# A change to a kernel

A Trainium2 kernel in raw Bass. Each change is traced through the code before it is run; then its result is given, and at the end why.

## The inputs

From the reference program:

~~~python
D_MODEL = 1024
BATCH = 1
SEQ = 512
DEPTH = 1
GRID_W = 64
CTX_LEN = 256
FNET_DIM = 512
FNET_GROUPS = 4
FNET_GROUP_DIM = FNET_DIM // FNET_GROUPS
HG_DIM = 512
HG_HEADS = 4
HG_HEAD_DIM = HG_DIM // HG_HEADS
HG_CHUNK = 16
D_FF = 2816
CONV_K = 3
N_MOD = 6
EPS = 1e-6
OFF_FNET = 0
OFF_Q = OFF_FNET + FNET_DIM
OFF_FF = OFF_Q + HG_DIM
OFF_FB = OFF_FF + HG_DIM
OFF_I = OFF_FB + HG_DIM
OFF_G = OFF_I + HG_DIM
OFF_GA = OFF_G + HG_DIM
OFF_GB = OFF_GA + D_MODEL
IN_DIM = OFF_GB + D_MODEL
DEPTH_2 = 2
N_MIXERS = 2
RET_HEADS = 4
RET_QK_DIM = D_MODEL // RET_HEADS
RET_V_DIM = 2 * D_MODEL // RET_HEADS
RET_CHUNK = 128
DECAY_EXP_FWD = 5.0
DECAY_EXP_BWD = 5.5
ROPE_BASE = 10000.0
CONV_WIDTH = 3
FFN_HIDDEN = -(-8 * D_MODEL // (3 * 256)) * 256
N_RET_LAYERS = (DEPTH_2 + N_MIXERS - 1) // N_MIXERS
N_CONV_LAYERS = DEPTH_2 // N_MIXERS
_drawn_inputs = setup_inputs
def setup_inputs(seed=0):
    out = dict(first_inputs(seed))
    for name, value in second_inputs(seed + 1).items():
        if name != "x":
            out[name + "_2"] = value
    return out
def setup_inputs(seed=0):
    import zlib
    import numpy as np
    out = dict(_drawn_inputs(seed))
    spreads = {}
    factors = {'ctx': 8.0,
     'c_ctx': 8.0,
     'hg_lb': 8.0,
     'hg_onorm_g': 4.394,
     'ffn_conv_b': 8.0,
     'norm_mix_2': 3.888,
     'norm_ffn_2': 6.544,
     'final_norm_2': 2.698}
    for name, (base, spread) in spreads.items():
        noise = np.random.default_rng([zlib.crc32(name.encode()), seed]).standard_normal(out[name].shape)
        drawn = base * np.exp(spread * noise) if base else spread * noise
        out[name] = jnp.asarray(drawn.astype(out[name].dtype))
    for name, factor in factors.items():
        out[name] = (out[name] * factor).astype(out[name].dtype)
    return out
~~~

## The kernel

This version passes the check below. Parts that the changes do not touch are left out, as marked.

~~~python
from contextlib import ExitStack
import numpy as np
import concourse.bass as bass
from concourse import mybir
F32 = mybir.dt.float32
F32R = mybir.dt.float32r
I32 = mybir.dt.int32
ALU = mybir.AluOpType
ACT = mybir.ActivationFunctionType
P = 128
D = 1024
KT = D // P
L, LC = 512, 256
LT, LCT = L // P, LC // P
GRID = 64
ROWS = L // GRID
FF = 2816
# ... lines 18 to 24 stand in the diff
RAW = 2
AHEAD = RING - 1
B_GATES = 0
B_VAL = B_GATES + 8
# ... lines 29 to 36 stand in the diff
B_SW0 = B_RET + 16 * HEADS
B_SD0 = B_SW0 + 2 * HT
B_CIN = B_SD0 + HT
# ... lines 40 to 43 left out
COLS = {}
# ... lines 45 to 53 left out
DEC_N = DEC_W + LCT * L
ROW_C2, ROW_C, ROW_CTX2 = range(3)
FOLDED = [(0, 0, 0, 1), (0, 1, 0, 1), (1, 0, 1, 1), (1, 1, 1, 1),
# ... lines 57 to 62 stand in the diff
    def plus(self, n):
        return Block(self.at + n, self.i, self.per)
    def count(self, n=0):
        return self.at + n if self.i is None else self.i * self.per + (self.at + n)
    def loads(self):
        first = 16 * (self.at // RAW + 1)
        return first if self.i is None else self.i * (16 * self.per // RAW) + first
def program(nc, wstream, ada_kn, ada_nk, x_in, ctx1_in, ctx2_in, cols_in, crow_in, ident_in, masks_in,
            dft1_in, dft2_in, rope_in, dec_in, out):
    with ExitStack() as ctx:
        def sem(name):
            return ctx.enter_context(nc.semaphore(name))
# ... lines 75 to 81 left out
        def sb(name, shape, dt=F32, at=None):
            nbytes = 4 * int(np.prod(shape[1:]))
            return nc.alloc_sbuf_tensor_at(name, shape, dt, offset=region(nbytes) if at is None else at)
# ... lines 85 to 88 left out
        KB = 1024
        r_hx = region(32 * KB)
        hx_hi = sb("hx_hi", [P, KT, L], F32R, r_hx)
        hx_lo = sb("hx_lo", [P, KT, L], F32R, r_hx + 16 * KB)
# ... lines 93 to 99 left out
        ident = sb("ident", [P, P])
# ... lines 101 to 108 left out
        ada = sb("ada", [P, 128])
# ... lines 110 to 115 left out
        r_scr = region(12 * KB)
        r_hc = region(16 * KB)
# ... lines 118 to 125 left out
        for n, at in ((1, r_arena + 72 * KB), (2, r_hx + 16 * KB)):
# ... lines 127 to 136 left out
        r_q, r_k, r_f, r_x, r_v = (r_arena + 16 * KB * n for n in range(5))
        hq = sb("hq", [P, LT, 2, HEADS, P], F32, r_q)
        hk = sb("hk", [P, LT, 2, HEADS, P], F32, r_k)
# ... lines 140 to 151 left out
        kd_x = [sb(f"kd_x{s}", [P, HEADS, P], F32, r_scr + (4 + 2 * s) * KB) for s in range(2)]
# ... lines 153 to 157 left out
        ho = sb("ho", [P, LT, 2, HEADS, P], F32, r_f)
        yb_hi = sb("yb_hi", [P, HEADS, L], F32R, r_q)
        yb_lo = sb("yb_lo", [P, HEADS, L], F32R, r_q + 8 * KB)
# ... lines 161 to 173 stand in the diff
        hid_hi = sb("hid_hi", [P, HT, L], F32R, r_hc)
        hid_lo = sb("hid_lo", [P, HT, L], F32R, r_hc + 44 * KB)
        sgate = [sb(f"sgate{s}", [P, L], F32, r_hc + (88 + 2 * s) * KB) for s in range(2)]
        hidden = [sb(f"hidden{s}", [P, L], F32, r_hc + (92 + 2 * s) * KB) for s in range(2)]
        zpad = [[sb(f"zpad{s}{k}", [P, ROWS + 2, GRID + 2], F32, r_scr + 2656 * (2 * s + k)) for k in range(2)]
# ... lines 179 to 205 left out
        bank = [ctx.enter_context(nc.psum_tensor(f"bank{n}", [P, L], F32)) for n in range(8)]
        bx, by = bank[0:2], bank[2:4]
# ... lines 208 to 212 left out
        hi_ready, lo_ready, block_done = sem("hi_ready"), sem("lo_ready"), sem("block_done")
        x_free, y_free = sem("x_free"), sem("y_free")
        ada_in = [sem(f"ada_in{s}") for s in range(2)]
        ada_done = sem("ada_done")
        ada_cols = sem("ada_cols")
        x_landed, ctx_landed = sem("x_landed"), sem("ctx_landed")
        cols_landed, crow_landed, ident_landed = sem("cols_landed"), sem("crow_landed"), sem("ident_landed")
        dft1_landed, dft2_landed, masks_landed = sem("dft1_landed"), sem("dft2_landed"), sem("masks_landed")
# ... lines 221 to 227 left out
        f_ready, k_ready, v_ready = sem("f_ready"), sem("k_ready"), sem("v_ready")
        kc_level, kc_turned, kd_ready, s0_mm, s_ready = (
            sem("kc_level"), sem("kc_turned"), sem("kd_ready"), sem("s0_mm"), sem("s_ready"))
        gs_ready = sem("gs_ready")
        level_ready, level_mm, chunk_ready = sem("level_ready"), sem("level_mm"), sem("chunk_ready")
        k_gathered = sem("k_gathered")
        k_turned, kd_copied, upd_mm, upd_done = sem("k_turned"), sem("kd_copied"), sem("upd_mm"), sem("upd_done")
        o_mm, o_ready, osq_ready, osum_mm, ostd, orstd, on_ready, yb_f, yb_h, yb_l = (
            sem("o_mm"), sem("o_ready"), sem("osq_ready"), sem("osum_mm"), sem("ostd"), sem("orstd"),
            sem("on_ready"), sem("yb_f"), sem("yb_h"), sem("yb_l"))
        folded = sem("folded")
        pq_mm, pq_ready, ya_mm, ya_f, ya_h, ya_l = (
            sem("pq_mm"), sem("pq_ready"), sem("ya_mm"), sem("ya_f"), sem("ya_h"), sem("ya_l"))
        m_f, m_h, m_l = sem("m_f"), sem("m_h"), sem("m_l")
# ... lines 242 to 266 left out
        n1x, n2, nmx, nffn0, nmix1, nffn1, nf2 = (Norm(shared, (sq, std, std, rstd), n, n) for n in range(7))
        n1c, nmc = (Norm(norm_sems(f"norm_c{n + 1}"), (c_sq[n], c_std[n], c_std[n], c_rstd[n])) for n in range(2))
        nf1 = Norm(norm_sems("norm_f"), (f_sq, f_std, f_root, f_rstd))
        def split_hi(act, b):
            nb = b.plus(AHEAD)
            if nb.at >= N_BLOCKS:
                return
            act.wait_ge(raw_ready[nb.at % RAW], nb.loads())
            if nb.at >= RING:
                act.wait_ge(block_done, nb.count(1 - RING))
            nc.scalar.activation(w_hi[nb.at % RING][:], w_raw[nb.at % RAW][:], ACT.Copy).then_inc(hi_ready, 1)
        def split_lo(dve, b):
            nb = b.plus(AHEAD)
            if nb.at >= N_BLOCKS:
                return
            dve.wait_ge(hi_ready, nb.count(1))
            nc.vector.tensor_tensor(w_lo[nb.at % RING][:], w_raw[nb.at % RAW][:],
                                    w_hi[nb.at % RING][:].bitcast(F32), ALU.subtract).then_inc(lo_ready, 1)
        def ada_load(act, a, i=None, per=0):
            n = a if i is None else i * per + a
            if a >= 2:
                act.wait_ge(ada_done, n - 1)
            src = ada_nk[a] if i is None else ada_nk[bass.ds(n, 1)].rearrange("o p n -> (o p) n")
            act.dma_start(ada_raw[a % 2][:], src).then_inc(ada_in[a % 2], 16)
        def ada_reduce(dve, a, row, i=None, per=0, row_c=None):
            landed = 16 * (a // 2 + 1)
            dve.wait_ge(ada_in[a % 2], landed if i is None else i * (16 * per // 2) + landed)
            n = a if i is None else i * per + a
            w = ada_raw[a % 2]
            if row_c is not None:
                nc.vector.tensor_tensor_reduce(crow[:, ROW_C, :], w[:], crow[:, row_c, :], 1.0, 0.0, ALU.mult, ALU.add,
                                               ada_sum[:, 4 + a % 4:5 + a % 4])
            nc.vector.tensor_tensor_reduce(w[:], w[:], crow[:, row, :], 1.0, 0.0, ALU.mult, ALU.add,
                                           ada_sum[:, a % 4:a % 4 + 1]).then_inc(ada_done, 1)
            dve.wait_ge(ada_done, n + 1)
            bias = COLS["ada_b"] + 16 + a
            if row_c is not None:
                nc.vector.tensor_tensor(ada_c[:, a - 32:a - 31], ada_sum[:, 4 + a % 4:5 + a % 4],
                                        cols[:, bias:bias + 1], ALU.add)
            if i is None:
                dst, bcol = ada[:, a:a + 1], cols[:, bias:bias + 1]
            else:
                dst, bcol = ada[:, bass.ds(n, 1)], cols[:, bass.ds(n + (COLS["ada_b"] + 16), 1)]
            nc.vector.tensor_tensor(dst, ada_sum[:, a % 4:a % 4 + 1], bcol, ALU.add).then_inc(ada_cols, 1)
        def three(out_ap, terms, first, last):
            n = 3 * len(terms)
            at = 0
            for sh, sl, mh, ml in terms:
                for s, m in ((sh, mh), (sh, ml), (sl, mh)):
                    ins = nc.tensor.matmul(out_ap, s, m, start=first and at == 0, stop=last and at == n - 1)
                    at += 1
            return ins
        def wtile(b, t):
            s = b.at % RING
            return w_hi[s][:, t * P:(t + 1) * P], w_lo[s][:, t * P:(t + 1) * P]
# ... lines 322 to 324 left out
        def square(act, nm, j, src, n=L, scale=None):
# ... lines 326 to 329 left out
        def add_square(dve, nm, j, n=L):
# ... lines 331 to 342 left out
        def norm_root(act, nm, n, src_bank, eps=eps_col):
# ... lines 344 to 350 left out
        def norm_rec(dve, nm, n=L):
# ... lines 352 to 376 left out
        def col(name, j, n=1):
            return cols[:, COLS[name] + j:COLS[name] + j + n]
# ... lines 379 to 409 left out
        UPDATES = [(0, 0), (LT - 1, 1), (1, 0), (LT - 2, 1), (2, 0), (LT - 3, 1)]
        JX = {"turn": 0, "gates": 8, "q": 16, "merge": 28, "up": 44, "turn2": 88, "ret": 96, "sw0": 96 + 10 * HEADS - 2}
# ... lines 412 to 414 left out
        JY = {"turn": 0, "gates": 8, "merge": 16, "out": 32, "down": 40, "ret": 48,
              "sw0": 48 + 16 * HEADS}
# ... lines 417 to 422 left out
        def before(base_count, i, per):
            return base_count if i is None else i * per + base_count
# ... lines 425 to 445 left out
        def take_x(pe, job, i=None, per=0):
            if job >= 2:
                pe.wait_ge(x_free, before(job - 1, i, per))
            return bx[job % 2]
        def take_y(pe, job, i=None, per=0):
            if job >= 2:
                pe.wait_ge(y_free, before(job - 1, i, per))
            return by[job % 2]
# ... lines 454 to 506 left out
        def pair_pe(pe, nm, pair, ends=True):
# ... lines 508 to 516 left out
        def block_pe(pe, b, dst):
            pe.wait_ge(lo_ready, b.count(1))
            for k in range(KT):
                wh, wl = wtile(b, k)
                ins = three(dst[:], [(wh, wl, hx_hi[:, k, :], hx_lo[:, k, :])], k == 0, k == KT - 1)
            ins.then_inc(block_done, 1)
# ... lines 523 to 561 left out
        def _(pe):
# ... lines 563 to 596 left out
            for n in range(2, 8):
# ... lines 598 to 600 left out
                for k in range(KT):
                    wh, wl = wtile(b, k)
# ... lines 603 to 624 left out
            for d in range(2):
                for h in range(HEADS):
                    for t in range(LCT):
                        ins = nc.tensor.matmul(bank[4 + d][:, h * P:(h + 1) * P], kd_c[:, d, h, t, :],
# ... lines 629 to 634 stand in the diff
                    for c in (c0, c0 + 1):
                        pe.wait_ge(level_ready, level_step(c0, r, c) + 1)
                        if r >= 1:
                            pe.wait_ge(k_gathered, level_step(c0, r, c) - 2 * (c0 // 2) - 1)
                        for h in range(HEADS):
                            dst = bw[c % 2][:, h * P:(h + 1) * P]
                            if r == 0:
                                ins = nc.tensor.matmul(dst, ksum[c % 2][:, h, :], hq[:, c, 0, h, :],
                                                       start=True, stop=True)
                            else:
# ... lines 645 to 668 stand in the diff
                for h in range(HEADS):
# ... lines 670 to 675 stand in the diff
                    pe.wait_ge(osq_ready, c - 1)
                for h in range(HEADS):
                    dst = bw[c % 2][:, h * P:(h + 1) * P]
                    nc.tensor.matmul(dst, v_x[:, c, h * P:(h + 1) * P], att[c][:, h, :], start=True, stop=False)
# ... lines 680 to 687 left out
            def pq_pe(t):
                for gp in range(2):
                    n = 2 * t + gp
                    if n >= 2:
                        pe.wait_ge(pq_ready, n - 1)
# ... lines 693 to 695 left out
                    ins.then_inc(pq_mm, 1)
            pe.wait_ge(dft1_landed, 16)
            pe.wait_ge(folded, 6)
            for c in range(3):
# ... lines 700 to 711 stand in the diff
            for g in range(HEADS):
                if g >= 2:
                    pe.wait_ge(ya_l, g - 1)
                for n, (t, cs, at, width) in enumerate(FOLDED):
                    ins = nc.tensor.matmul(bw[g % 2][:, at * P:(at + width) * P], pq[:, t, g, cs * P:(cs + 1) * P],
# ... lines 717 to 742 stand in the diff
                return Block(B_UP + u, i, 4), take_x(pe, JX["up"] + u, i, 4)
            pair_pe(pe, n2, [up_job(None, u) for u in range(2)])
            for u in (2, 3):
                block_pe(pe, *up_job(None, u))
# ... lines 747 to 749 left out
            def context_pe(job):
                if job == 0:
                    pe.wait_ge(ctx2_landed, 16)
                if job < 4:
                    for j in (2 * job, 2 * job + 1):
                        dst = take_x(pe, JX["turn2"] + j)
# ... lines 756 to 764 left out
            def wo_pe(b0, jy, i, ready):
                for n in range(4):
                    b = Block(b0 + n, i, 16)
                    pe.wait_ge(lo_ready, b.count(1))
                    for u in range(2):
                        dst = take_y(pe, jy + 2 * n + u, i, 16)
# ... lines 771 to 882 left out
        def swiglu_act(act, w, first_block, jx, jy, ada0_at):
            with act.Fori(0, HT // 2) as i:
                for u in range(2):
# ... lines 886 to 889 left out
                    act.wait_ge(block_done, b.count(1))
                    act.wait_ge(lo_ready, b.count(AHEAD - 1))
                    nc.scalar.activation(sw[u][:], bx[(jx + u) % 2][:], ACT.Silu).then_inc(x_free, 1)
                    split_hi(act, b.plus(1))
                    if ada0_at is not None:
                        ada_load(act, ada0_at + 2 * u + 2, i, 4)
# ... lines 896 to 905 stand in the diff
        def down_act(act, first_block, job0, norms, ada_of, beside):
            ends = [tiles[-1][0].at - first_block for _, tiles in down_jobs(first_block)]
            for n in range(HT + 1):
# ... lines 909 to 911 left out
                for j in range(KT):
                    if ends[j] == n - 1:
                        act.wait_ge(y_free, job0 + j + 1)
# ... lines 915 to 917 left out
        def osqrt(act, c):
            act.wait_ge(osum_mm, c + 1)
            if c >= 1:
                act.wait_ge(orstd, c)
            nc.scalar.activation(std[:], bn[:], ACT.Sqrt, scale=1.0 / P, bias=eps_col[:]).then_inc(ostd, 1)
        @block.scalar
        def _(act):
# ... lines 925 to 958 left out
            for n in range(8):
# ... lines 960 to 966 left out
                nc.scalar.activation(sig[n % 2][:, :L], bx[n % 2][:], ACT.Sigmoid).then_inc(x_free, 1)
                nc.scalar.activation(sig[n % 2][:, L:], by[n % 2][:, :LC], ACT.Sigmoid).then_inc(y_free, 1)
                act.wait_ge(x_free, JX["gates"] + n + 1)
                nc.scalar.activation(hf[:, :, 1 - d, h, :], sig[n % 2][:, :L].rearrange("p (c t) -> p c t", c=LT),
                                     ACT.Identity, scale=oml[:, h:h + 1], bias=lb[:, h:h + 1]).then_inc(f_ready, 1)
                act.wait_ge(y_free, JY["gates"] + n + 1)
                nc.scalar.activation(fc[:, 1 - d, h, :], sig[n % 2][:, L:], ACT.Identity, scale=oml[:, h:h + 1],
# ... lines 974 to 979 stand in the diff
                nc.scalar.activation(dst, six[t][:], ACT.Copy).then_inc(v_ready, 1)
# ... lines 981 to 986 stand in the diff
                ins.then_inc(x_free, 1)
            for g in range(4):
                act.wait_ge(kc_turned, g + 1)
                nc.scalar.activation(kd_c[:, g // 2, 2 * (g % 2):2 * (g % 2) + 2, :, :].rearrange("p h t n -> p (h t n)"),
                                     bw[g % 2][:], ACT.Copy).then_inc(kd_ready, 1)
            for d in range(2):
# ... lines 993 to 1005 stand in the diff
                            if r >= 2:
                                act.wait_ge(level_mm, n - 1)
# ... lines 1008 to 1072 stand in the diff
            def conv_in(i, s, at):
                for k in range(2):
                    b = Block(B_UP + 2 * (at + s) + k, i, 4)
                    split_hi(act, b)
                    act.wait_ge(block_done, b.count(1))
# ... lines 1078 to 1081 left out
                    src = bx[k][:].rearrange("p (r c) -> p r c", r=ROWS)
                    nc.scalar.activation(zpad[s][k][:, 1:ROWS + 1, 1:GRID + 1], src, ACT.Copy)
                    nc.scalar.activation(acc[s][k][:], bx[k][:], ACT.Identity, scale=centre, bias=bias).then_inc(x_free, 1)
            def conv_out(i, s, at):
# ... lines 1086 to 1090 left out
                dst = hid_hi[:, at + s, :] if i is None else \
# ... lines 1092 to 1277 left out
        def down_dve(dve, first_block, job0, gate, norms, ada_of, beside=none):
            jobs = list(down_jobs(first_block))
            inside = 0
            for n in range(HT):
                split_lo(dve, Block(first_block + n))
                ada_of(n)
                for ct, tiles in jobs:
                    if tiles[-1][0].at == first_block + n:
                        if tiles[-1][1] == KT - 1:
                            dve.wait_ge(block_done, first_block + n + 1)
                        else:
                            inside += 1
                            dve.wait_ge(down_done[first_block], inside)
                        nc.vector.scalar_tensor_tensor(out=res[:, ct, :], in0=by[(job0 + ct) % 2][:], scalar=gate(ct),
                                                       in1=res[:, ct, :], op0=ALU.mult, op1=ALU.add)\
                            .then_inc(y_free, 1)
# ... lines 1294 to 1302 stand in the diff
                add_square(dve, nm, j - 1)
        def ybrest(dve, c):
            dve.wait_ge(yb_f, c + 1)
            dve.wait_ge(yb_h, c + 1)
            nc.vector.tensor_tensor(yb_lo[:, :, c * P:(c + 1) * P], yt[c % 2][:].rearrange("p (h n) -> p h n", h=HEADS),
                                    yb_hi[:, :, c * P:(c + 1) * P].bitcast(F32), ALU.subtract).then_inc(yb_l, 1)
        @block.vector
        def _(dve):
# ... lines 1311 to 1344 left out
            for n in range(8):
# ... lines 1346 to 1349 left out
                ada_reduce(dve, n, ROW_C)
                dve.wait_ge(f_ready, 2 * n + 2)
                nc.vector.tensor_scalar(hk[:, :, d, h, :], hf[:, :, 1 - d, h, :], -1.0, 1.0, ALU.mult, ALU.add)\
# ... lines 1353 to 1369 stand in the diff
            dve.wait_ge(s0_mm, 2)
            at = 0
            for c0 in (0, 2):
                for c in (c0, c0 + 1):
                    nc.vector.tensor_tensor(ksum[c % 2][:], hk[:, c, 0, :, :], hk[:, c, 1, :, :], ALU.add)\
# ... lines 1375 to 1382 stand in the diff
                        if r == 0:
                            nc.vector.tensor_tensor(att[c][:], src,
                                                    ident[:].rearrange("p (o n) -> p o n", o=1).to_broadcast([P, HEADS, P]),
                                                    ALU.mult)
                            nc.vector.tensor_tensor(hq[:, c], hq[:, c], hf[:, c], ALU.mult).then_inc(level_ready, 1)
# ... lines 1388 to 1402 left out
            def fold_step(n):
# ... lines 1404 to 1406 left out
                elif n == 1:
                    nc.vector.tensor_tensor(fold[1][:], q[1], q[3], ALU.add).then_inc(folded, 1)
                elif n == 2:
                    nc.vector.tensor_tensor(q[2], q[0], q[2], ALU.subtract).then_inc(folded, 1)
                elif n == 3:
                    nc.vector.tensor_tensor(q[3], q[1], q[3], ALU.subtract).then_inc(folded, 1)
                elif n == 4:
                    dve.wait_ge(folded, 4)
# ... lines 1415 to 1421 stand in the diff
                    dve.wait_ge(upd_done, n - 1)
                old = (S_ENTER_F if d == 0 else S_ENTER_B)[c]
                new = S_ENTER_F[c + 1] if d == 0 else S_ENTER_B[c - 1]
                for h in range(HEADS):
                    ins = nc.vector.scalar_tensor_tensor(out=new[:, h, :], in0=old[:, h, :],
# ... lines 1427 to 1434 stand in the diff
                dve.wait_ge(gs_ready, HEADS)
                if c >= 2:
                    dve.wait_ge(yb_l, c - 1)
                y3 = yt[c % 2][:].rearrange("p (h n) -> p h n", h=HEADS)
                nc.vector.tensor_tensor(y3, ho[:, c, 0, :, :], rstd[:].rearrange("p (h n) -> p h n", h=HEADS),
                                        ALU.mult).then_inc(on_ready, 1)
                dve.wait_ge(on_ready, c + 1)
                nc.vector.tensor_tensor(y3, y3, gs[:, :, c * P:(c + 1) * P], ALU.mult).then_inc(yb_f, 1)
                if c >= 1:
                    ybrest(dve, c - 1)
            ybrest(dve, LT - 1)
            for g in range(HEADS):
# ... lines 1447 to 1470 stand in the diff
                                               in1=cols[:, gain_at:gain_at + 8], op0=ALU.add,
# ... lines 1472 to 1478 stand in the diff
            dve.wait_ge(n2.lo, n2.tiles + KT)
            with dve.Fori(0, HT // 2) as i:
                for s in range(2):
                    dve.wait_ge(x_free, before(JX["up"] + 2 * s + 2, i, 4))
# ... lines 1483 to 1762 left out
def stream_blocks(inputs):
    def tiles(w, cols=P):
        r, n = w.shape
        return w.reshape(r // P, P, n // cols, cols).transpose(2, 1, 0, 3)
# ... lines 1767 to 1770 left out
    def rows(w):
        return w.reshape(4, 2, P, L).transpose(0, 2, 1, 3)
    def pairs(a, b):
        return np.stack([a, b], 1).reshape((-1,) + a.shape[1:])
    w_in = inputs["w_in"][0]
# ... lines 1776 to 1784 stand in the diff
    for h in range(HEADS):
        parts += [tiles(ret[:, h * 256:(h + 1) * 256]), tiles(ret[:, D + h * 256:D + (h + 1) * 256])]
        parts += outs[h - 1:h]
        gate = tiles(ret[:, 4 * D + h * L:4 * D + (h + 1) * L])
        early = 2 if h == 0 else 0
# ... lines 1790 to 1799 left out
def small_columns(inputs):
    def col(v):
        return v.reshape(-1, P).T
# ... lines 1803 to 1806 left out
    parts = [col(inputs["c"][0]), col(inputs["c_ctx"]), col(inputs["norm1_g"][0]), col(inputs["norm2_g"][0]),
# ... lines 1808 to 1824 left out
    dft2 = np.stack([c0, -s0, c2, -s2, c1, c3, -s1, -s3, -s1, s3, -c1, c3], 1)
# ... lines 1826 to 1833 left out
    scale = 256.0 ** -0.5
# ... lines 1835 to 1846 left out
    inputs = {k: np.asarray(v) for k, v in inputs.items()}
# ... lines 1848 to 1868 left out
~~~

## The check

Each version is built for the chip and then run in the instruction-level simulator with its race detector on. The run must end, and the outputs must be finite and agree with the reference within bounds. A version can fail by a data race, a semaphore race, a deadlock, NaN or inf, wrong values, a read of memory that it has not written, or a refusal by the build. The simulator fills memory that was never written with NaN and refuses most reads of bytes that still belong to an earlier tile.

## Change 1, to the kernel above

~~~diff
--- before.py
+++ after.py
@@ -18,7 +18,7 @@
 HT = FF // P
 HEADS = 4
 LEVELS = 7
-STEPS = LT * (LEVELS + 1) // 8
+STEPS = 2 * (LEVELS + 1) * LT // 2
 EPS = 1e-6
 BLK = KT * P
 RING = 4
@@ -29,8 +29,9 @@
 B_Q = B_VAL + 4
 B_FNET = B_Q + 4
 B_G = B_FNET + 4
-B_MERGE = B_G + 4
-B_OUT = B_MERGE + 24
+B_GATE = B_G + 4
+B_MERGE = B_GATE + 10
+B_OUT = B_MERGE + 14
 B_UP = B_OUT + 8
 B_DOWN = B_UP + 2 * HT
 B_RET = B_DOWN + HT
@@ -57,6 +58,15 @@
           (2, 0, 2, 2), (2, 1, 2, 2), (3, 0, 2, 2), (3, 1, 2, 2)]
 FOLDED_TABLE = [0, 1, 2, 3, 4, 6, 8, 10]
 TAPS = [(k, t) for t in range(9) if t != 4 for k in range(2)]
+MERGED = [("gate", 5, 0), ("gate", 5, 1), ("join", 0), ("gate", 6, 0), ("join", 1), ("gate", 6, 1), ("join", 2),
+          ("gate", 7, 0), ("join", 3), ("gate", 7, 1), ("join", 4), ("join", 5), ("join", 6), ("join", 7)]
+BEHIND_SCAN, BEHIND_UPDATES, BEHIND_READOUT = 110, 128, 144
+def scan_units(step):
+    return step * BEHIND_SCAN // STEPS
+def starts(lo, hi):
+    return [m for m in range(18) if lo <= KT * m < hi]
+def ends(lo, hi):
+    return [m for m in range(18) if lo < KT * (m + 1) <= hi]
 class Block:
     def __init__(self, at, i=None, per=0):
         self.at, self.i, self.per = at, i, per
@@ -161,13 +171,14 @@
         ut = sb("ut", [P, HEADS, L], F32, r_hc)
         gs = sb("gs", [P, HEADS, L], F32, r_hc + 8 * KB)
         pq = sb("pq", [P, LT, HEADS, 2 * P], F32, r_k)
-        dft2 = sb("dft2", [P, 12, P], F32, r_v + 8 * KB)
+        dft2 = sb("dft2", [P, 12, P], F32, r_v)
         fold = [sb(f"fold{s}", [P, HEADS, P], F32, r_scr + 2 * KB * s) for s in range(2)]
         ya_hi = sb("ya_hi", [P, HEADS, L], F32R, r_x)
         ya_lo = sb("ya_lo", [P, HEADS, L], F32R, r_x + 8 * KB)
         yt = [sb(f"yt{s}", [P, L], F32, r_scr + (8 + 2 * s) * KB) for s in range(2)]
-        gate_a = [sb(f"gate_a{s}", [P, L], F32, r_scr + 2 * KB * s) for s in range(2)]
-        gate_b = [sb(f"gate_b{s}", [P, L], F32, r_scr + (4 + 2 * s) * KB) for s in range(2)]
+        gate_at = [[r_f + 2 * KB, r_v + 8 * KB], [r_f + 6 * KB, r_v + 10 * KB], [r_f + 10 * KB, r_f + 14 * KB],
+                   [r_v + 12 * KB, r_v + 14 * KB]] + [[r_hc + 4 * n * KB, r_hc + (4 * n + 2) * KB] for n in range(4)]
+        gate = [[sb(f"gate{u}_{kind}", [P, L], F32, gate_at[u][kind]) for kind in range(2)] for u in range(KT)]
         mt = [sb(f"mt{s}", [P, L], F32, r_scr + (8 + 2 * s) * KB) for s in range(2)]
         m_hi = sb("m_hi", [P, KT, L], F32R, r_k)
         m_lo = sb("m_lo", [P, KT, L], F32R, r_f)
@@ -629,6 +640,20 @@
                                                v_c[:, t, h * P:(h + 1) * P], start=(t == 0), stop=(t == LCT - 1))
                 ins.then_inc(s0_mm, 1)
             pe.wait_ge(x_free, JX["q"] + 4)
+            dense_at = [0]
+            def dense_pe(upto):
+                while dense_at[0] < upto:
+                    m, k = divmod(dense_at[0], KT)
+                    b = Block(B_FNET + m)
+                    if k == 0:
+                        take_x(pe, JX["q"] + 4 + m)
+                        pe.wait_ge(lo_ready, b.count(1))
+                    wh, wl = wtile(b, k)
+                    ins = three(bx[(JX["q"] + 4 + m) % 2][:], [(wh, wl, hx_hi[:, k, :], hx_lo[:, k, :])],
+                                k == 0, k == KT - 1)
+                    if k == KT - 1:
+                        ins.then_inc(block_done, 1)
+                    dense_at[0] += 1
             step = 0
             for c0 in (0, 2):
                 for r in range(LEVELS + 1):
@@ -645,24 +670,21 @@
                                 ins = nc.tensor.matmul(dst, level_k[c % 2][:, h * P:(h + 1) * P],
                                                        pair_halves(hq, c, r - 1, h), start=True, stop=True)
                         ins.then_inc(level_mm, 1)
-                        b, part = Block(B_FNET + step // STEPS), step % STEPS
-                        if part == 0:
-                            fg = take_x(pe, JX["q"] + 4 + step // STEPS)
-                            pe.wait_ge(lo_ready, b.count(1))
-                        for k in range(part * KT // STEPS, (part + 1) * KT // STEPS):
-                            wh, wl = wtile(b, k)
-                            ins = three(fg[:], [(wh, wl, hx_hi[:, k, :], hx_lo[:, k, :])], k == 0, k == KT - 1)
-                        if part == STEPS - 1:
-                            ins.then_inc(block_done, 1)
                         step += 1
-            pe.wait_ge(x_free, JX["merge"])
-            for n, (c, d) in enumerate(UPDATES):
+                        dense_pe(scan_units(step))
+            def turn_keys(n):
+                c, d = UPDATES[n]
                 pe.wait_ge(chunk_ready, c + 1)
                 if n >= 2:
                     pe.wait_ge(kd_copied, n - 1)
                 for h in range(HEADS):
-                    ins = nc.tensor.transpose(bx[n % 2][:, h * P:(h + 1) * P], hk[:, c, d, h, :], ident[:])
+                    ins = nc.tensor.transpose(bank[4 + n % 2][:, h * P:(h + 1) * P], hk[:, c, d, h, :], ident[:])
                 ins.then_inc(k_turned, 1)
+            pe.wait_ge(s_ready, 2)
+            for n in range(2):
+                turn_keys(n)
+            for n, (c, d) in enumerate(UPDATES):
+                dense_pe(BEHIND_SCAN + (n + 1) * (BEHIND_UPDATES - BEHIND_SCAN) // len(UPDATES))
                 pe.wait_ge(kd_copied, n + 1)
                 if n >= 2:
                     pe.wait_ge(upd_done, n - 1)
@@ -670,6 +692,8 @@
                     ins = nc.tensor.matmul(by[n % 2][:, h * P:(h + 1) * P], kd_x[n % 2][:, h, :],
                                            v_x[:, c, h * P:(h + 1) * P], start=True, stop=True)
                 ins.then_inc(upd_mm, 1)
+                if n + 2 < len(UPDATES):
+                    turn_keys(n + 2)
             pe.wait_ge(upd_done, len(UPDATES))
             def o_pe(c):
                 if c >= 2:
@@ -700,12 +724,16 @@
                 o_pe(c)
             osum_pe(0)
             o_pe(3)
+            dense_pe(BEHIND_UPDATES + 5)
             osum_pe(1)
             pq_pe(0)
             osum_pe(2)
+            dense_pe(BEHIND_UPDATES + 9)
             pq_pe(1)
+            dense_pe(BEHIND_UPDATES + 13)
             osum_pe(3)
             pq_pe(2)
+            dense_pe(BEHIND_READOUT)
             pq_pe(3)
             pe.wait_ge(pq_ready, 2 * LT)
             pe.wait_ge(dft2_landed, 16)
@@ -717,26 +745,20 @@
                                            dft2[:, FOLDED_TABLE[n]:FOLDED_TABLE[n] + width, :].rearrange("p w n -> p (w n)"),
                                            start=n == 0, stop=n == len(FOLDED) - 1, skip_group_check=True)
                 ins.then_inc(ya_mm, 1)
-            with pe.Fori(0, 2) as i:
-                for u in range(4):
-                    for kind in range(2):
-                        b = Block(B_MERGE + 3 * u + kind, i, 12)
-                        dst = take_x(pe, JX["merge"] + 2 * u + kind, i, 8)
-                        pe.wait_ge(lo_ready, b.count(1))
-                        for k in range(KT):
-                            wh, wl = wtile(b, k)
-                            ins = three(dst[:], [(wh, wl, hx_hi[:, k, :], hx_lo[:, k, :])], k == 0, k == KT - 1)
-                        ins.then_inc(block_done, 1)
-                    b = Block(B_MERGE + 3 * u + 2, i, 12)
-                    pe.wait_ge(lo_ready, b.count(1))
-                    pe.wait_ge(ya_l, HEADS)
-                    pe.wait_ge(yb_l, LT)
-                    for br, (yh, yl) in enumerate(((ya_hi, ya_lo), (yb_hi, yb_lo))):
-                        dst = take_y(pe, JY["merge"] + 2 * u + br, i, 8)
-                        for k in range(HEADS):
-                            wh, wl = wtile(b, HEADS * br + k)
-                            ins = three(dst[:], [(wh, wl, yh[:, k, :], yl[:, k, :])], k == 0, k == HEADS - 1)
-                    ins.then_inc(block_done, 1)
+            for n, (what, u, *kind) in enumerate(MERGED):
+                b = Block(B_MERGE + n)
+                if what == "gate":
+                    block_pe(pe, b, take_x(pe, JX["merge"] + 2 * u + kind[0]))
+                    continue
+                pe.wait_ge(lo_ready, b.count(1))
+                pe.wait_ge(ya_l, HEADS)
+                pe.wait_ge(yb_l, LT)
+                for br, (yh, yl) in enumerate(((ya_hi, ya_lo), (yb_hi, yb_lo))):
+                    dst = take_y(pe, JY["merge"] + 2 * u + br)
+                    for k in range(HEADS):
+                        wh, wl = wtile(b, HEADS * br + k)
+                        ins = three(dst[:], [(wh, wl, yh[:, k, :], yl[:, k, :])], k == 0, k == HEADS - 1)
+                ins.then_inc(block_done, 1)
             square_pe(pe, B_OUT, JY["out"], m_hi, m_lo, m_l)
             norm_pe(pe, n2, L, bn)
             def up_job(i, u):
@@ -896,10 +918,11 @@
                     act.wait_ge(y_free, before(jy + u + 1, i, 2))
                     nc.scalar.activation(hid_hi[:, bass.ds(i * 2 + u, 1), :].rearrange("p o n -> p (o n)"), sw[u][:],
                                          ACT.Copy).then_inc(sw_h[w], 1)
-        def square_act(act, first_block, job0, nm):
+        def square_act(act, first_block, job0, nm, beside=none):
             for j in range(KT + 1):
                 if j < KT:
                     split_hi(act, Block(first_block + j))
+                    beside(j)
                 if j >= 1:
                     act.wait_ge(y_free, job0 + j)
                     square(act, nm, j - 1, res)
@@ -974,6 +997,7 @@
                                      bias=lb[:, h:h + 1]).then_inc(f_ready, 1)
             for n in range(4):
                 split_hi(act, Block(B_VAL + n))
+                ada_load(act, 9 + n)
             act.wait_ge(block_done, B_VAL + 4)
             for t in range(LT + LCT):
                 dst = v_x[:, t, :] if t < LT else v_c[:, t - LT, :]
@@ -981,6 +1005,7 @@
             for n in range(4):
                 b = Block(B_Q + n)
                 split_hi(act, b)
+                ada_load(act, 13 + n)
                 act.wait_ge(block_done, b.count(1))
                 for d in range(2):
                     ins = nc.scalar.activation(hq[:, :, d, n, :], bx[n % 2][:].rearrange("p (c t) -> p c t", c=LT), ACT.Silu)
@@ -993,13 +1018,25 @@
                 act.wait_ge(s0_mm, d + 1)
                 nc.scalar.activation(s_init[:, d, :, :].rearrange("p h n -> p (h n)"), bank[4 + d][:], ACT.Copy)\
                     .then_inc(s_ready, 1)
+            def dense_out(m):
+                src = bx[(JX["q"] + 4 + m) % 2]
+                act.wait_ge(block_done, B_FNET + m + 1)
+                if m < HEADS:
+                    nc.scalar.activation(ut[:, m, :], src[:], ACT.Copy).then_inc(x_free, 1)
+                elif m < 2 * HEADS:
+                    nc.scalar.activation(gs[:, m - HEADS, :], src[:], ACT.Silu).then_inc(x_free, 1)
+                else:
+                    u, kind = divmod(m - 2 * HEADS, 2)
+                    nc.scalar.activation(gate[u][kind][:], src[:], ACT.Sigmoid).then_inc(x_free, 1)
+            def gain_gs(h):
+                act.wait_ge(x_free, JX["q"] + 4 + HEADS + h + 1)
+                nc.scalar.activation(gs[:, h, :], gs[:, h, :], ACT.Copy, scale=col("onorm", h)).then_inc(gs_ready, 1)
             step = 0
             for c0 in (0, 2):
                 for r in range(LEVELS + 1):
                     for c in (c0, c0 + 1):
-                        fg, h = step // STEPS, step // STEPS % HEADS
-                        if step % STEPS == 0:
-                            split_hi(act, Block(B_FNET + fg))
+                        for m in starts(scan_units(step), scan_units(step + 1)):
+                            split_hi(act, Block(B_FNET + m))
                         if r >= 1:
                             n = level_step(c0, r, c)
                             act.wait_ge(level_ready, n + 1)
@@ -1008,65 +1045,82 @@
                             nc.scalar.activation(level_k[c % 2][:].rearrange(
                                 "p (b h i) -> p b h i", h=2, i=1 << (r - 1)), pair_halves(hk, c, r - 1), ACT.Copy)\
                                 .then_inc(k_gathered, 1)
-                        if step % STEPS == STEPS - 1:
-                            act.wait_ge(block_done, B_FNET + fg + 1)
-                            if fg < HEADS:
-                                nc.scalar.activation(ut[:, h, :], bx[fg % 2][:], ACT.Copy).then_inc(x_free, 1)
-                            else:
-                                nc.scalar.activation(gs[:, h, :], bx[fg % 2][:], ACT.Silu).then_inc(x_free, 1)
+                        if step >= 1:
+                            for m in ends(scan_units(step - 1), scan_units(step)):
+                                dense_out(m)
+                                if m in range(HEADS + 1, 2 * HEADS + 1):
+                                    gain_gs(m - HEADS - 1)
                         step += 1
-            act.wait_ge(x_free, JX["merge"])
-            for h in range(HEADS):
-                nc.scalar.activation(gs[:, h, :], gs[:, h, :], ACT.Copy, scale=col("onorm", h)).then_inc(gs_ready, 1)
-            for n in range(len(UPDATES)):
-                act.wait_ge(k_turned, n + 1)
-                if n >= 2:
-                    act.wait_ge(upd_mm, n - 1)
-                nc.scalar.activation(kd_x[n % 2][:].rearrange("p h n -> p (h n)"), bx[n % 2][:], ACT.Copy)\
-                    .then_inc(kd_copied, 1)
-            act.wait_ge(chunk_ready, LT)
-            act.dma_start(dft2[:], dft2_in).then_inc(dft2_landed, 16)
-            for c in range(LT):
+            for m in ends(scan_units(STEPS - 1), BEHIND_SCAN):
+                dense_out(m)
+            each = (BEHIND_UPDATES - BEHIND_SCAN) // len(UPDATES)
+            for n in range(len(UPDATES) + 1):
+                if n < len(UPDATES):
+                    act.wait_ge(k_turned, n + 1)
+                    if n >= 2:
+                        act.wait_ge(upd_mm, n - 1)
+                    nc.scalar.activation(kd_x[n % 2][:].rearrange("p h n -> p (h n)"), bank[4 + n % 2][:], ACT.Copy)\
+                        .then_inc(kd_copied, 1)
+                if n >= 1:
+                    for m in starts(BEHIND_SCAN + (n - 1) * each, BEHIND_SCAN + n * each):
+                        split_hi(act, Block(B_FNET + m))
+                    for m in ends(BEHIND_SCAN + (n - 1) * each, BEHIND_SCAN + n * each):
+                        dense_out(m)
+            def readout(c):
                 act.wait_ge(o_mm, c + 1)
                 nc.scalar.activation(ho[:, c, 0, :, :].rearrange("p h n -> p (h n)"), bw[c % 2][:], ACT.Copy)\
                     .then_inc(o_ready, 1)
                 if c >= 2:
                     act.wait_ge(osum_mm, c - 1)
                 nc.scalar.activation(sq[c % 2][:], bw[c % 2][:], ACT.Square).then_inc(osq_ready, 1)
-                if c >= 1:
-                    osqrt(act, c - 1)
-            for c in range(LT):
-                for n in (2 * c, 2 * c + 1):
-                    act.wait_ge(pq_mm, n + 1)
-                    nc.scalar.activation(pq[:, n // 2, 2 * (n % 2):2 * (n % 2) + 2, :].rearrange("p g n -> p (g n)"),
-                                         by[n % 2][:], ACT.Copy).then_inc(pq_ready, 1)
-                if c == 1:
-                    osqrt(act, LT - 1)
+            def channels(n):
+                act.wait_ge(pq_mm, n + 1)
+                nc.scalar.activation(pq[:, n // 2, 2 * (n % 2):2 * (n % 2) + 2, :].rearrange("p g n -> p (g n)"),
+                                     by[n % 2][:], ACT.Copy).then_inc(pq_ready, 1)
+            def branch_hi(c):
                 act.wait_ge(yb_f, c + 1)
                 nc.scalar.activation(yb_hi[:, :, c * P:(c + 1) * P],
                                      yt[c % 2][:].rearrange("p (h n) -> p h n", h=HEADS), ACT.Copy).then_inc(yb_h, 1)
+            readout(0)
+            readout(1)
+            osqrt(act, 0)
+            readout(2)
+            osqrt(act, 1)
+            readout(3)
+            act.dma_start(dft2[:], dft2_in).then_inc(dft2_landed, 16)
+            split_hi(act, Block(B_FNET + 16))
+            for n in (0, 1):
+                channels(n)
+            osqrt(act, 2)
+            for n in (2, 3):
+                channels(n)
+            split_hi(act, Block(B_FNET + 17))
+            osqrt(act, 3)
+            branch_hi(0)
+            for n in (4, 5):
+                channels(n)
+            branch_hi(1)
+            for n in (6, 7):
+                channels(n)
+            for m in (16, 17):
+                dense_out(m)
+            for c in (2, 3):
+                branch_hi(c)
             for g in range(HEADS):
                 act.wait_ge(ya_mm, g + 1)
                 nc.scalar.activation(in_order(ya_hi, g), by_phase(bw[g % 2]), ACT.Copy).then_inc(ya_h, 1)
-            act.wait_ge(yb_l, LT)
-            act.wait_ge(ya_l, HEADS)
-            with act.Fori(0, 2) as i:
-                for u in range(4):
-                    for kind in range(2):
-                        b = Block(B_MERGE + 3 * u + kind, i, 12)
-                        split_hi(act, b)
-                        ada_load(act, 9 + 3 * u + kind, i, 12)
-                        act.wait_ge(block_done, b.count(1))
-                        nc.scalar.activation((gate_a if kind == 0 else gate_b)[u % 2][:], bx[kind][:], ACT.Sigmoid)\
-                            .then_inc(x_free, 1)
-                    b = Block(B_MERGE + 3 * u + 2, i, 12)
-                    split_hi(act, b)
-                    ada_load(act, 9 + 3 * u + 2, i, 12)
-                    act.wait_ge(m_f, before(u + 1, i, 4))
-                    nc.scalar.activation(m_hi[:, bass.ds(i * 4 + u, 1), :].rearrange("p o n -> p (o n)"), mt[u % 2][:],
-                                         ACT.Copy).then_inc(m_h, 1)
+            for n, (what, u, *kind) in enumerate(MERGED):
+                b = Block(B_MERGE + n)
+                split_hi(act, b)
+                ada_load(act, 17 + n)
+                if what == "gate":
+                    act.wait_ge(block_done, b.count(1))
+                    nc.scalar.activation(gate[u][kind[0]][:], bx[kind[0]][:], ACT.Sigmoid).then_inc(x_free, 1)
+                else:
+                    act.wait_ge(m_f, u + 1)
+                    nc.scalar.activation(m_hi[:, u, :], mt[u % 2][:], ACT.Copy).then_inc(m_h, 1)
             act.wait_ge(m_l, KT)
-            square_act(act, B_OUT, JY["out"], n2)
+            square_act(act, B_OUT, JY["out"], n2, lambda j: ada_load(act, 31 + j) if j < 2 else None)
             norm_root(act, n2, L, bn)
             norm_hi(act, n2, L, lambda j: ada[:, 8 + j:9 + j], hx_hi)
             act.wait_ge(n2.lo, n2.tiles + KT)
@@ -1294,9 +1348,10 @@
                         for nm in norms:
                             add_square(dve, nm, ct - 1)
                         beside(ct)
-        def square_dve(dve, first_block, job0, gate, nm):
+        def square_dve(dve, first_block, job0, gate, nm, beside=none):
             for j in range(KT):
                 split_lo(dve, Block(first_block + j))
+                beside(j)
                 dve.wait_ge(block_done, first_block + j + 1)
                 nc.vector.scalar_tensor_tensor(out=res[:, j, :], in0=by[(job0 + j) % 2][:], scalar=gate(j),
                                                in1=res[:, j, :], op0=ALU.mult, op1=ALU.add).then_inc(y_free, 1)
@@ -1353,17 +1408,22 @@
                     .then_inc(k_ready, 1)
                 nc.vector.tensor_scalar(kc[:, d, h, :], fc[:, 1 - d, h, :], -1.0, 1.0, ALU.mult, ALU.add)\
                     .then_inc(k_ready, 1)
-            for n in range(4):
-                split_lo(dve, Block(B_VAL + n))
-            dve.wait_ge(k_ready, 16)
-            for l in range(LEVELS + 1):
-                if l >= 1:
+            def context_level(l):
+                if l == 0:
+                    dve.wait_ge(k_ready, 16)
+                else:
                     dve.wait_ge(kc_level, l)
                 t_in = fc[:].rearrange("p d h n -> p (d h n)") if l == 0 else tc[(l - 1) % 2][:, :2 * HEADS * LC >> l]
                 t_out = tc[l % 2][:, :2 * HEADS * LC >> (l + 1)] if l < LEVELS else None
                 decay_keys(kc, t_in, l, t_out).then_inc(kc_level, 1)
             for n in range(4):
+                split_lo(dve, Block(B_VAL + n))
+                ada_reduce(dve, 8 + n, ROW_C)
+                for l in (2 * n, 2 * n + 1):
+                    context_level(l)
+            for n in range(4):
                 split_lo(dve, Block(B_Q + n))
+                ada_reduce(dve, 12 + n, ROW_C)
             dve.wait_ge(x_free, JX["q"] + 4)
             dve.wait_ge(masks_landed, 16)
             dve.wait_ge(kd_ready, 4)
@@ -1375,8 +1435,9 @@
                         .then_inc(level_ready, 1)
                 for r in range(LEVELS + 1):
                     for c in (c0, c0 + 1):
-                        if at % STEPS == STEPS // 2:
-                            split_lo(dve, Block(B_FNET + at // STEPS))
+                        if at >= 1:
+                            for m in starts(scan_units(at - 1), scan_units(at)):
+                                split_lo(dve, Block(B_FNET + m))
                         at += 1
                         dve.wait_ge(level_mm, at)
                         src = bw[c % 2][:].rearrange("p (h n) -> p h n", h=HEADS)
@@ -1415,7 +1476,14 @@
                     nc.vector.tensor_tensor(q[0], fold[0][:], fold[1][:], ALU.add).then_inc(folded, 1)
                 else:
                     nc.vector.tensor_tensor(q[1], fold[0][:], fold[1][:], ALU.subtract).then_inc(folded, 1)
+            each = (BEHIND_UPDATES - BEHIND_SCAN) // len(UPDATES)
             for n, (c, d) in enumerate(UPDATES):
+                if n == 0:
+                    for m in starts(scan_units(STEPS - 1), BEHIND_SCAN):
+                        split_lo(dve, Block(B_FNET + m))
+                else:
+                    for m in starts(BEHIND_SCAN + (n - 1) * each, BEHIND_SCAN + n * each):
+                        split_lo(dve, Block(B_FNET + m))
                 fold_step(n)
                 dve.wait_ge(upd_mm, n + 1)
                 if n >= 2:
@@ -1427,8 +1495,12 @@
                                                          scalar=ttot[:, c, HEADS * (1 - d) + h:HEADS * (1 - d) + h + 1],
                                                          in1=by[n % 2][:, h * P:(h + 1) * P], op0=ALU.mult, op1=ALU.add)
                 ins.then_inc(upd_done, 1)
+            for m in starts(BEHIND_UPDATES - each, BEHIND_UPDATES) + [16]:
+                split_lo(dve, Block(B_FNET + m))
             dve.wait_ge(o_mm, LT)
             for c in range(LT):
+                if c == 2:
+                    split_lo(dve, Block(B_FNET + 17))
                 dve.wait_ge(ostd, c + 1)
                 nc.vector.reciprocal(rstd[:], std[:]).then_inc(orstd, 1)
                 dve.wait_ge(orstd, c + 1)
@@ -1447,24 +1519,23 @@
                 dve.wait_ge(ya_h, g + 1)
                 nc.vector.tensor_tensor(in_order(ya_lo, g), by_phase(bw[g % 2]), in_order(ya_hi, g).bitcast(F32),
                                         ALU.subtract).then_inc(ya_l, 1)
-            with dve.Fori(0, 2) as i:
-                for u in range(4):
-                    for kind in range(3):
-                        split_lo(dve, Block(B_MERGE + 3 * u + kind, i, 12))
-                        ada_reduce(dve, 8 + 3 * u + kind, ROW_C, i, 12)
-                    dve.wait_ge(block_done, Block(B_MERGE + 3 * u + 2, i, 12).count(1))
-                    dve.wait_ge(x_free, before(JX["merge"] + 2 * u + 2, i, 8))
-                    nc.vector.tensor_tensor(gate_a[u % 2][:], gate_a[u % 2][:], by[0][:], ALU.mult).then_inc(y_free, 1)
-                    nc.vector.tensor_tensor(gate_b[u % 2][:], gate_b[u % 2][:], by[1][:], ALU.mult).then_inc(y_free, 1)
-                    dve.wait_ge(y_free, before(JY["merge"] + 2 * u + 2, i, 8))
-                    nc.vector.tensor_tensor(mt[u % 2][:], gate_a[u % 2][:], gate_b[u % 2][:], ALU.add).then_inc(m_f, 1)
-                    dve.wait_ge(m_f, before(u + 1, i, 4))
-                    dve.wait_ge(m_h, before(u + 1, i, 4))
-                    ms = bass.ds(i * 4 + u, 1)
-                    nc.vector.tensor_tensor(m_lo[:, ms, :].rearrange("p o n -> p (o n)"), mt[u % 2][:],
-                                            m_hi[:, ms, :].rearrange("p o n -> p (o n)").bitcast(F32),
-                                            ALU.subtract).then_inc(m_l, 1)
-            dve.wait_ge(ada_cols, 32)
+            for n, (what, u, *kind) in enumerate(MERGED):
+                b = Block(B_MERGE + n)
+                split_lo(dve, b)
+                ada_reduce(dve, 16 + n, ROW_C)
+                if what == "gate":
+                    continue
+                dve.wait_ge(block_done, b.count(1))
+                dve.wait_ge(x_free, JX["merge"] + 2 * u + 2)
+                for kind in range(2):
+                    nc.vector.tensor_tensor(gate[u][kind][:], gate[u][kind][:], by[kind][:], ALU.mult).then_inc(y_free, 1)
+                dve.wait_ge(y_free, JY["merge"] + 2 * u + 2)
+                nc.vector.tensor_tensor(mt[u % 2][:], gate[u][0][:], gate[u][1][:], ALU.add).then_inc(m_f, 1)
+                dve.wait_ge(m_f, u + 1)
+                dve.wait_ge(m_h, u + 1)
+                nc.vector.tensor_tensor(m_lo[:, u, :], mt[u % 2][:], m_hi[:, u, :].bitcast(F32), ALU.subtract)\
+                    .then_inc(m_l, 1)
+            dve.wait_ge(ada_cols, 30)
             def modulation(at, gain_at, count, v=0, src=None):
                 s = ada if src is None else src
                 nc.vector.scalar_tensor_tensor(out=mod_a[:, v, :], in0=s[:, at:at + 8], scalar=1.0,
@@ -1472,7 +1543,9 @@
                                                op1=ALU.mult).then_inc(mod_ready, 1)
                 dve.wait_ge(mod_ready, count)
             modulation(16, COLS["norm2"], 3)
-            square_dve(dve, B_OUT, JY["out"], lambda j: ada[:, j:j + 1], n2)
+            square_dve(dve, B_OUT, JY["out"], lambda j: ada[:, j:j + 1], n2,
+                       lambda j: ada_reduce(dve, 30 + j, ROW_C) if j < 2 else None)
+            dve.wait_ge(ada_cols, 32)
             dve.wait_ge(y_free, JY["out"] + 8)
             norm_rec(dve, n2)
             norm_lo(dve, n2, res, L, lambda j: mod_a[:, 0, j:j + 1], lambda j: ada[:, 8 + j:9 + j], hx_hi, hx_lo)
@@ -1776,9 +1849,11 @@
     fnet, q, f_f, f_b, val, g = (w_in[:, n * L:(n + 1) * L] for n in range(6))
     gate_a, gate_b = w_in[:, 6 * L:6 * L + D], w_in[:, 6 * L + D:]
     wab = np.concatenate([tiles(inputs["w_a"][0]), tiles(inputs["w_b"][0])], 2)
-    merge = np.stack([tiles(gate_a), tiles(gate_b), wab], 1).reshape(-1, P, KT, P)
+    gates = [tiles(gate_a), tiles(gate_b)]
+    early = pairs(gates[0][:5], gates[1][:5])
+    merge = np.stack([wab[u] if what == "join" else gates[kind[0]][u] for what, u, *kind in MERGED])
     up = inputs["ffn_up"][0]
-    parts = [tiles(f_f), tiles(f_b), rows(val), tiles(q), tiles(fnet), tiles(g), merge, tiles(inputs["w_out"][0]),
+    parts = [tiles(f_f), tiles(f_b), rows(val), tiles(q), tiles(fnet), tiles(g), early, merge, tiles(inputs["w_out"][0]),
              pairs(tiles(up[:, :FF]), tiles(up[:, FF:])), tall(inputs["ffn_down"][0])]
     ret, w_o = inputs["ret_w_qkvg_2"][0], inputs["ret_w_o_2"][0]
     outs = [tiles(w_o[h * L:(h + 1) * L]).reshape(4, 2, P, HEADS, P).transpose(0, 2, 1, 3, 4) for h in range(HEADS)]
~~~

### Trace

1. The hunks in order.
 - Constants: `STEPS` changes; the stream is renumbered with `B_GATE`, 10 early gate blocks and 14 merge blocks. `MERGED`, `scan_units`, `starts` and `ends` are added.
 - Buffers: `dft2` moves to `r_v`; the `gate` pairs sit in `r_f`, `r_v` and `r_hc`.
 - PE scan: `dense_pe` spreads blocks over the scan, updates and readout on `bx`. `turn_keys` moves from `bx` to `bank[4]` and `bank[5]`.
 - PE merge: the `Fori` becomes a walk of `MERGED`.
 - ACT: `square_act` gets `beside`; earlier `ada_load` calls; new `dense_out`, `gain_gs`, and reordered scan, updates, readout and merge.
 - DVE: context levels interleaved with `ada_reduce`; `split_lo` placed by `starts`; merge walk; `ada_cols` waits of 30, then 32.
 - Host: `early` and the reordered `merge`.

2. Stream numbering. Before: `B_MERGE = B_G + 4`, then 24 blocks. Now 10 + 14 = 24, so `B_OUT` is unchanged. `early` holds gates 0..4 in a/b pairs (10 blocks), matching `divmod(m - 2 * HEADS, 2)` for m = 8..17. `MERGED` has 6 gates and 8 joins, 14 entries. The host and the chip agree.

3. X jobs. `JX["q"]` is 16, so dense block m is job 20 + m, giving 20..37. Gates u = 5..7 are jobs 28 + 2u + kind = 38..43, and `"up"` is 44. The bank is m % 2 on both sides in the dense part and `kind` in the merge. The counts close.

4. Gate placement against later tiles. `m_lo[:, u, :]` lies at `r_f` + 2u KB. `gate[0][0]` (+2) is consumed at join 0 before join 1 writes there. `gate[1][0]` (+6) is consumed at join 1 before join 3. `gate[2]` (+10, +14) is consumed at join 2 before joins 5 and 7. `ho[:, c, 0]` covers `r_f` + 4c KB for 2 KB, so it misses all four. Gate 4 overlies `ut`; `dense_out(16)` follows `channels(7)`, whose `pq_mm` 8 covers every `ut` read. Gates 6 and 7 overlie `gs`; `branch_hi(3)` waits on `yb_f` 4 first. These close. What else lives at `r_v` + 8..16 KB and where the scan last reads `hf` stand in left-out lines.

5. `dft2` at `r_v` is 6 KB over what was likely `v_x`. Its load follows `readout(3)`, which waits on `o_mm` 4, so the readout matmuls on `v_x` are complete.

6. `turn_keys` on banks 4 and 5: `pe.wait_ge(s_ready, 2)` covers the ACT reads of the initial states, and `kd_copied, n - 1` covers reuse. This closes.

7. The scan's numbers. `STEPS = 2 * (LEVELS + 1) * LT // 2` = 2·8·4//2 = 32, which is the number of (c0, r, c) trips. `scan_units(step)` = step·110//32: 0, 3, 6, 10, 13, 17, 20, 24, 27, ... At the last trips, 30 gives 103, 31 gives 106 and 32 gives 110. On PE, trip s issues the level matmuls, then `step += 1`, then `dense_pe(scan_units(step))`. After trip s, PE has issued `scan_units(s + 1)` units, and block m − 1 is finished at unit 8m.

8. The splits on ACT. `split_hi(act, Block(B_FNET + m))` prepares block m + 3 and waits `act.wait_ge(block_done, nb.count(1 - RING))` = B_FNET + m + 3 + 1 − 4 = B_FNET + m. That needs dense block m − 1 complete, or 8m units. In trip s, ACT does this for each m in `starts(scan_units(step), scan_units(step + 1))`, before the `if r >= 1` part that does the gather.
 - Trip 0: range [0, 3), m = 0. It waits for `block_done` = B_FNET, the Q blocks already finished. It passes.
 - Trip 1: range [3, 6), no m.
 - Trip 2 (c0 = 0, r = 1, c = 0): range [6, 10), m = 1. It waits for B_FNET + 1, so dense block 0 must be complete, which takes 8 units.

9. Can PE reach 8 units by then? After trip 1 PE has issued `scan_units(2)` = 6 units. Units 6 and 7 come only in `dense_pe(scan_units(3))`, at the end of PE's trip 2. PE's trip 2 first runs `pe.wait_ge(level_ready, ...)` and, with r = 1, `pe.wait_ge(k_gathered, level_step(c0, r, c) - 2 * (c0 // 2) - 1)`.

10. The value of that wait. `level_step` is left out, but its uses fix it. ACT frees `level_k[c % 2]` with `if r >= 2: act.wait_ge(level_mm, n - 1)`, and `level_mm` rises once per trip, r = 0 included. The earlier user of the slot is two trips back, so n is the trip index and n = 2 here. The PE wait is 2 − 0 − 1 = 1, the very gather of this trip. For c0 = 2, r = 1, c = 2 it gives 18 − 2 − 1 = 15, which is 14 gathers of the first pair plus one; the formula is consistent.

11. Who could raise `k_gathered` to 1? The printed increment is ACT's `level_k` copy, `.then_inc(k_gathered, 1)`, under `if r >= 1`. In trips 0 and 1, r is 0, so the first one is in trip 2, after `split_hi` of m = 1. ACT waits for `block_done` B_FNET + 1 before it. The cycle is: ACT's split waits for dense block 0; its units 6 and 7 stand behind PE's `k_gathered` ≥ 1; that increment stands behind ACT's split. In-order engine queues cannot pass a wait.

12. Does the weight supply offer another way round? Block 0's `lo_ready` comes from `split_lo(B_Q + 1)`, already given, so weights are not missing. No other printed line finishes dense block 0, since only `dense_pe` at k = 7 increments for it. In the old code, `split_hi` at `step % STEPS == 0` with `STEPS` 4 waited for a block whose last part had been issued in the previous trip, so the cycle is new. DVE only waits behind `level_mm` 3 and cannot help.

13. Remaining places, briefly. On DVE `starts(scan_units(at - 1), scan_units(at))` is delayed by one trip and has no part in this. `ada_load` counts run 0..7, 9..12, 13..16, 17..30, 31, 32; whether 8 is issued stands in left-out lines, as in the previous version, where the loop also began at 9. `ada_cols` 30 covers 16..23 for the modulation. The merge joins wait on `block_done`, `x_free` and `y_free` in counts that close.

14. Weighing. The cycle at trip 2 depends on no timing: on every schedule PE stops with 6 of 8 units issued and ACT stops before its first gather. It is met early, before any of the new gate buffers is written, so possible overlaps in `r_v` or `r_f` cannot show first. The forecast is a hang in the first pair of chunks.

Verdict before the run: it deadlocks (chance of passing: 3 in 100).

### Result

The version deadlocked.

~~~text
DeadlockException: Deadlock detected!
simulate(): machine quiescent with 43 timeline(s) still parked — deadlock:
  core 0 I-10690: parked on SemWait { wait: SyncWait { sync_type: semaphore, id: 148, ant_name: Some("level_mm"), wait_mode: sem_ge_imm, wait_value: Some(3), wait_reg: None }, receive_overhead_ns: 11 }
  core 0 I-1154: parked on SemWait { wait: SyncWait { sync_type: semaphore, id: 150, ant_name: Some("k_gathered"), wait_mode: sem_ge_imm, wait_value: Some(1), wait_reg: None }, receive_overhead_ns: 29 }
  core 0 I-13678: parked on SemWait { wait: SyncWait { sync_type: semaphore, id: 225, ant_name: Some("norm_lo"), wait_mode: sem_ge_imm, wait_value: Some(16), wait_reg: None }, receive_overhead_ns: 35 }
[cut]
~~~

## Trying a fix

Steps 8 to 11 found it: `k_gathered` ≥ 1 is PE's wait, `level_mm` ≥ 3 matches DVE's; the message is cut. Splits must follow the gather. The same slip recurs: `osqrt(act, 1)` precedes the split behind `orstd` 1, and `osqrt(act, 3)` precedes `branch_hi(0)`.

~~~diff
--- before.py
+++ after.py
@@ -1036,6 +1036,4 @@
                 for r in range(LEVELS + 1):
                     for c in (c0, c0 + 1):
-                        for m in starts(scan_units(step), scan_units(step + 1)):
-                            split_hi(act, Block(B_FNET + m))
                         if r >= 1:
                             n = level_step(c0, r, c)
@@ -1051,4 +1049,6 @@
                                 if m in range(HEADS + 1, 2 * HEADS + 1):
                                     gain_gs(m - HEADS - 1)
+                        for m in starts(scan_units(step), scan_units(step + 1)):
+                            split_hi(act, Block(B_FNET + m))
                         step += 1
             for m in ends(scan_units(STEPS - 1), BEHIND_SCAN):
@@ -1082,4 +1082,5 @@
                 nc.scalar.activation(yb_hi[:, :, c * P:(c + 1) * P],
                                      yt[c % 2][:].rearrange("p (h n) -> p h n", h=HEADS), ACT.Copy).then_inc(yb_h, 1)
+            split_hi(act, Block(B_FNET + 16))
             readout(0)
             readout(1)
@@ -1089,5 +1090,4 @@
             readout(3)
             act.dma_start(dft2[:], dft2_in).then_inc(dft2_landed, 16)
-            split_hi(act, Block(B_FNET + 16))
             for n in (0, 1):
                 channels(n)
@@ -1096,6 +1096,6 @@
                 channels(n)
             split_hi(act, Block(B_FNET + 17))
+            branch_hi(0)
             osqrt(act, 3)
-            branch_hi(0)
             for n in (4, 5):
                 channels(n)
~~~

After the gather, PE can finish trip s, so the split's block is done; DVE takes it one trip later. `split_hi` of block 16 now needs only block 15, which `dense_out(15)` already awaited. `branch_hi(0)` needs `yb_f` 1, from before `ybrest(0)`, and then `orstd` 3 can follow. Split order and counts stay the same. The risk left is a race on gate buffers over `r_v` or `r_f`, whose earlier users are left out. Chance of passing: 77 in 100.

The patched version passed the check.

The run confirms that the reordered queues drain and the outputs agree; it ran in the simulator, not on a chip. The scan hunk cures the cycle of steps 8 to 11; the message shows PE's wait in it, and ACT's `block_done` wait is not among the lines shown. The two readout moves mend cycles found by reading, and neither was tested alone. "Needs only block 15" omits `act.wait_ge(raw_ready[nb.at % RAW], nb.loads())`. Given up: a split ahead of its trip's gather. Delaying ACT's split by one trip, as on DVE, would likely do too.

## Why change 1 failed

The rule comes from the code: waits on one engine's queue are met in order, so a wait may stand ahead of a handshake only if what it waits for can happen without that handshake. Before the change, the split's block had its last part issued a trip earlier.

The readout breaks the same rule twice. ACT's `osqrt(act, 1)` waits for DVE's first reciprocal, which stood behind `split_lo` of block 16, and that waits for the `split_hi` that ACT had after `osqrt(act, 1)`. Likewise `osqrt(act, 3)` waits for DVE's reciprocal at c = 2, behind `ybrest(dve, 0)`, which needs `branch_hi(0)`. The old order had no dense split in the readout, and made the `yb_hi` copy for c = 0, now `branch_hi(0)`, before `osqrt(act, LT - 1)`.

A chip would hang too, since no timing can meet any of these waits.

The trace in hindsight. The forecast of a hang in the first pair of chunks was right. Steps 8 to 11 decided it, and the message confirms the `k_gathered` value that step 10 inferred without `level_step`. Steps 4, 5 and 13 lean on left-out lines; the patched version keeps those buffers and loads and passed, so their doubts did not come true in the simulator.

The trace missed two later cycles in the readout, one through `split_hi` of block 16 and one through `branch_hi(0)`. Both follow from printed lines. Neither was seen in a run, because the first hang hid them and the try mended all three together.

To carry over. When work paced by units is interleaved with a scan, compare, trip by trip, the units already issued before the other engine's next handshake with what each buffer-reuse wait needs. When queue items are reordered by hand, repeat this for every wait on another engine, also after a first cycle is found.
